# A change to a kernel

A Trainium2 kernel in Tile. Each change is traced through the code before it is run; then its result is given, and at the end why.

## The inputs

From the reference program:

~~~python
D_MODEL = 2048
BATCH = 1
SEQ = 256
DEPTH = 2
GRID_W = 64
CTX_LEN = 256
EPS = 1e-6
NA_HEADS = 16
NA_HEAD_DIM = 128
NA_WIDTH = NA_HEADS * NA_HEAD_DIM
NA_KH = 8
NA_KW = 16
SSD_HEAD_DIM = 64
SSD_WIDTH = D_MODEL
SSD_HEADS = SSD_WIDTH // SSD_HEAD_DIM
SSD_GROUPS = 8
SSD_HPG = SSD_HEADS // SSD_GROUPS
SSD_STATE = 128
SSD_CONV = 5
SSD_CHUNK = 128
SSD_XBC = SSD_WIDTH + 2 * SSD_GROUPS * SSD_STATE
SC_WIDTH = D_MODEL
SC_CONV = 3
MIX_WIDTH = NA_WIDTH + SSD_WIDTH
COL_Q = 0
COL_GATE_A = COL_Q + NA_WIDTH
COL_Z = COL_GATE_A + NA_WIDTH
COL_K = COL_Z + SSD_WIDTH
COL_V = COL_K + NA_WIDTH
COL_XBC = COL_V + NA_WIDTH
COL_DT = COL_XBC + SSD_XBC
EVEN_IN = COL_DT + 2 * SSD_HEADS
ODD_IN = 4 * SC_WIDTH
N_EVEN = (DEPTH + 1) // 2
N_ODD = DEPTH // 2
kernel_name = 'hybrid_natten_ssd_shortconv_dit'
_drawn_inputs = setup_inputs
def setup_inputs(seed: int = 0) -> dict:
    key = jax.random.key(seed)
    ks = jax.random.split(key, 21)
    nrm = jax.random.normal
    dt0 = jnp.exp(jax.random.uniform(ks[11], (N_EVEN, 2, SSD_HEADS), minval=float(np.log(1e-3)), maxval=float(np.log(1e-1))))
    return {
        'x': nrm(ks[0], (BATCH, SEQ, D_MODEL), jnp.float32),
        'c': nrm(ks[1], (BATCH, D_MODEL), jnp.float32),
        'ctx': nrm(ks[2], (BATCH, CTX_LEN, D_MODEL), jnp.float32),
        'c_ctx': nrm(ks[3], (D_MODEL,), jnp.float32),
        'ada_w': nrm(ks[4], (DEPTH, D_MODEL, 3 * D_MODEL), jnp.float32) * (0.5 * D_MODEL ** -0.5),
        'ada_b': nrm(ks[5], (DEPTH, 3 * D_MODEL), jnp.float32) * 0.02,
        'norm_g': 1.0 + 0.05 * nrm(ks[6], (DEPTH, D_MODEL), jnp.float32),
        'na_ssd_w_in': nrm(ks[7], (N_EVEN, D_MODEL, EVEN_IN), jnp.float32) * D_MODEL ** -0.5,
        'ssd_conv_w': nrm(ks[8], (N_EVEN, SSD_CONV, SSD_XBC), jnp.float32) * SSD_CONV ** -0.5,
        'ssd_conv_b': nrm(ks[9], (N_EVEN, SSD_XBC), jnp.float32) * 0.02,
        'ssd_a_log': jnp.log(jax.random.uniform(ks[10], (N_EVEN, 2, SSD_HEADS), minval=1.0, maxval=16.0)),
        'ssd_dt_bias': dt0 + jnp.log(-jnp.expm1(-dt0)),
        'ssd_d': 1.0 + 0.1 * nrm(ks[12], (N_EVEN, SSD_HEADS), jnp.float32),
        'ssd_norm_g': 1.0 + 0.05 * nrm(ks[13], (N_EVEN, SSD_WIDTH), jnp.float32),
        'q_norm_g': 1.0 + 0.05 * nrm(ks[14], (N_EVEN, NA_HEAD_DIM), jnp.float32),
        'k_norm_g': 1.0 + 0.05 * nrm(ks[15], (N_EVEN, NA_HEAD_DIM), jnp.float32),
        'na_rpb': nrm(ks[16], (N_EVEN, NA_HEADS, 2 * NA_KH - 1, 2 * NA_KW - 1), jnp.float32) * 0.1,
        'na_ssd_w_out': nrm(ks[17], (N_EVEN, MIX_WIDTH, D_MODEL), jnp.float32) * MIX_WIDTH ** -0.5,
        'sc_w_in': nrm(ks[18], (N_ODD, D_MODEL, ODD_IN), jnp.float32) * D_MODEL ** -0.5,
        'sc_conv_w': nrm(ks[19], (N_ODD, SC_CONV, SC_WIDTH), jnp.float32) * SC_CONV ** -0.5,
        'sc_w_out': nrm(ks[20], (N_ODD, SC_WIDTH, D_MODEL), jnp.float32) * SC_WIDTH ** -0.5,
    }
def setup_inputs(seed=0):
    import zlib
    import numpy as np
    out = dict(_drawn_inputs(seed))
    spreads = {}
    factors = {'ctx': 3.036,
     'ssd_conv_b': 8.0,
     'ssd_d': 7.602,
     'ssd_norm_g': 4.706,
     'q_norm_g': 8.0,
     'k_norm_g': 8.0,
     'na_rpb': 64.0}
    for name, (base, spread) in spreads.items():
        noise = np.random.default_rng([zlib.crc32(name.encode()), seed]).standard_normal(out[name].shape)
        drawn = base * np.exp(spread * noise) if base else spread * noise
        out[name] = jnp.asarray(drawn.astype(out[name].dtype))
    for name, factor in factors.items():
        out[name] = (out[name] * factor).astype(out[name].dtype)
    return out
~~~

## The kernel

This version passes the check below. Parts that the changes do not touch are left out, as marked.

~~~python
from collections import defaultdict, deque
from contextlib import ExitStack
import concourse.bass as bass
import concourse.tile as tile
from concourse import mybir
from concourse._compat import with_exitstack
F32 = mybir.dt.float32
F32R = mybir.dt.float32r
AF = mybir.ActivationFunctionType
ALU = mybir.AluOpType
AX = mybir.AxisListType
D = 2048
# ... lines 13 to 25 left out
for _name, _w in (("ident", 128), ("sel", 2), ("mhalf", 16), ("mid", 16), ("strip", 384), ("mask", 64)):
# ... lines 27 to 29 left out
class Plan:
    NAMES = {"PE": "PE", "DVE": "DVE", "Activation": "ACT", "Pool": "POOL", "SP": "SP"}
    RATE = 270.0
    def __init__(self):
        self.t = dict.fromkeys(("PE", "DVE", "ACT", "POOL", "SP"), 0.0)
# ... lines 35 to 37 left out
    def keys(self, ap):
        a, n = ap.ap, ap.tensor.name
        if type(ap.tensor).__name__ == "Tile" and not n.startswith("dram"):
            lo = ap.offset % a[0][0] if a[0][0] else ap.offset
# ... lines 42 to 45 left out
        hi = ap.offset + sum(abs(s) * (c - 1) for s, c in a)
        return [(n, u) for u in range(ap.offset // 256, hi // 256 + 1)]
    def ready(self, aps):
        return max((self.w[k] for a in aps for k in self.keys(a)), default=0.0)
# ... lines 50 to 55 left out
    def cost(self, e, op, i, ins, outs):
        n = max(self.size(a) for a in ins + outs)
        if e == "PE":
# ... lines 59 to 80 left out
    def add(self, b):
# ... lines 82 to 89 left out
        for k in ko:
            s = max(s, 0.0 if e == "PE" else self.w[k] + 60, self.r[k] + 60)
# ... lines 92 to 120 left out
def kernel_body(ctx: ExitStack, tc, x, cx, ada0, w0, adaT, w_in, w_out, sc_in, sc_out, rpb, small, const,
                       strict, rows, scr, out):
    nc = tc.nc
    PS = bass.MemoryType.PSUM
    sb = ctx.enter_context(tc.tile_pool(name="sb", bufs=1))
    pj = ctx.enter_context(tc.tile_pool(name="pj", bufs=1, space=PS))
    dr = ctx.enter_context(tc.tile_pool(name="dr", bufs=1, space=bass.MemoryType.DRAM))
    ctx.enter_context(tc.manual_schedule())
    V, S, G, T, DMA = nc.vector, nc.scalar, nc.gpsimd, nc.tensor, nc.sync
    DMA2 = nc.scalar
    plan = Plan()
    E = plan.add
    def st(shape, tag, dt=F32, name=None):
        return sb.tile(list(shape), dt, tag=tag, name=name or tag, bufs=1)
    def drt(shape, name):
        return dr.tile(list(shape), F32, name="dram_" + name)
# ... lines 137 to 156 left out
    def take(pool):
        b = min(pool, key=lambda a: plan.last[a.tensor.name])
# ... lines 159 to 161 left out
    two = lambda ap: ap.rearrange("p (a b) -> p a b", a=2)
    four = lambda ap: ap.rearrange("p (a b) -> p a b", a=4)
    def mm(o, l, r, start, stop):
        E(T.matmul(o, l, r, start=start, stop=stop, skip_group_check=True))
# ... lines 166 to 206 left out
    def may(task, hor, isurg):
# ... lines 208 to 216 left out
        now, t = plan.t["PE"], plan.t["ACT" if eng == "AQ" else eng]
        rdy = plan.ready(aps)
        if eng == "AQ":
            return t <= now + hor and rdy <= t
        if hor < 2000 and nb and sorted(plan.last[b.tensor.name] for b in free_b)[nb - 1] + 3000 > now:
            return False
        if hor < 2000:
            rdy += 4000 if eng == "PE" else 2000 if eng == "DVE" else 0
        if eng == "PE":
            if nb:
                rdy = max(rdy, sorted(plan.last[b.tensor.name] for b in free_b)[nb - 1])
# ... lines 228 to 255 left out
    def force(ok, qs=(urgent, side)):
        pump()
        while not ok():
            best = None
            for q in qs:
                for task in list(q):
# ... lines 262 to 271 left out
                    else:
                        if len(free_b) < nb:
                            continue
                        when_ = max(plan.t["ACT" if eng == "AQ" else eng], plan.ready(f))
# ... lines 276 to 294 left out
    when = lambda f: ("if", f, 0)
    sm = st([128, NSMALL], "small")
    E(DMA2.dma_start(sm[:, :NFIRST], small[:, :NFIRST]))
    cs_ = st([128, NCONST], "const")
    E(DMA2.dma_start(cs_[:, :CFIRST], const[:, :CFIRST]))
    P_ = lambda n: sm[:, _off[n][0]:_off[n][1]]
    C_ = lambda n: cs_[:, _coff[n][0]:_coff[n][1]]
    ident, strip, mask, mid, mhalf = C_("ident"), C_("strip"), C_("mask"), C_("mid"), C_("mhalf")
# ... lines 303 to 305 left out
    RAW, HL = {}, {}
# ... lines 307 to 311 left out
    def issue():
        while (loads or later) and (free_r or (loads and callable(loads[0]))):
# ... lines 314 to 316 left out
            if later and (not loads or (ngem[0] < loads[0][7] and len(RAW) - ngem[0] >= 5 - loads[0][7])):
                kind, key, w, r0, nb, c0, n = later.popleft()
                ngem[0] += 1
            elif loads:
                kind, key, w, r0, nb, c0, n, _ = loads.popleft()
# ... lines 322 to 325 left out
            if w is ada0 or w is w0 or w is adaT:
                E(DMA.dma_start(raw, w[r0]))
            else:
                E(DMA.dma_start(v, w[r0:r0 + nb * 128, c0:c0 + n].rearrange("(b p) c -> p b c", p=128)))
            RAW[key] = (raw, v)
    nw = [0]
    room = [2]
    def weight(w, r0, nb, c0, n):
        loads.append(("w", nw[0], w, r0, nb, c0, n, room[0]))
# ... lines 335 to 340 left out
    def split():
        k = pos["split"]
        raw, v = RAW.pop(k)
# ... lines 344 to 363 left out
        E(V.tensor_tensor(out=Lo, in0=v, in1=H.bitcast(F32), op=ALU.subtract))
# ... lines 365 to 367 left out
    def lows_try():
        while lows and not hold[0] and plan.ready([lows[0][1]]) <= max(plan.t["PE"], plan.t["DVE"]) + 200:
            low_part()
    def split_half(b):
        raw, v = RAW[0]
        H, Lo = (w[0].rearrange("p (b c) -> p b c", b=2) for w in (WH, WL))
        E(S.copy(H[:, b], v[:, b]))
        def rest():
            E(V.tensor_tensor(out=Lo[:, b], in0=v[:, b], in1=H[:, b].bitcast(F32), op=ALU.subtract))
            if b:
                RAW.pop(0)
# ... lines 379 to 384 left out
    def splits_try():
# ... lines 386 to 388 left out
        while free_w and pos["split"] in RAW:
            if plan.ready([RAW[pos["split"]][1]]) > max(plan.t["PE"], plan.t["ACT"]) + 300:
# ... lines 391 to 393 left out
    def use(ahead=0):
        k = pos["use"] + ahead
        while pos["split"] <= k:
            while pos["split"] not in RAW:
                issue()
                if pos["split"] not in RAW:
                    force(lambda: pos["split"] in RAW, (urgent, side, back))
# ... lines 401 to 420 left out
    def q_proj(w, c0, nc_, rows=D):
        room[0] = 2 if w is w_in and c0 >= COL_K else 1
        nb = 1024 // nc_
        for r0 in range(0, rows, nb * 128):
            if w is w_in and (COL_G <= c0 < COL_K or COL_C <= c0 < COL_DT):
                shifted.add(nw[0])
            weight(w, r0, nb, c0, nc_)
# ... lines 428 to 430 left out
    def later_loads():
        started[0] = True
        free_r[:] = [a for a in free_r if a.tensor.name not in spare_names]
        for q, blocks in enumerate(GEM):
            for h in range(2):
                for m in blocks:
                    later.append(("g", ("gem", m, h), adaT, 2 * m + h, 1, 0, 1024))
# ... lines 438 to 442 left out
    E(V.scalar_tensor_tensor(out=cth, in0=cth, scalar=1.0, in1=sm[:, 0:32], op0=ALU.add, op1=ALU.mult))
    csil = st([128, 32], "csil")
    E(V.tensor_scalar(out=csil, in0=cth, scalar1=0.5, scalar2=None, op0=ALU.mult))
# ... lines 446 to 454 left out
    loads.append(lambda: E(DMA.dma_start(sm[:, NFIRST:], small[:, NFIRST:])))
    loads.append(lambda: E(DMA.dma_start(cs_[:, CFIRST:], const[:, CFIRST:])))
# ... lines 457 to 482 left out
    for r0 in (0, 1024):
        weight(w_in, r0, 8, COL_DT, 64)
# ... lines 485 to 501 left out
    def rstd(o, s, n, eps, w):
        E(V.tensor_scalar(out=o, in0=s, scalar1=1.0 / n, scalar2=eps, op0=ALU.mult, op1=ALU.add))
        E(G.tensor_tensor(out=o, in0=o, in1=mhalf[:, :w], op=ALU.pow))
    XS = {}
    ssq = st([128, 16], "ssq")
    def x_load(t):
        src = x if t < 2 else cx
        r0 = (t % 2) * 128
        xt = xrow[t] if t < 2 else st([128, D], ("KT", "KL")[t % 2], name=f"x{t}")
        for q in range(0, 4, 2):
            E(DMA.dma_start(xt[:, q * 512:(q + 2) * 512], src[r0:r0 + 128, q * 512:(q + 2) * 512]))
# ... lines 513 to 517 left out
    E(V.tensor_scalar(out=bs1, in0=P_("ab0")[:, 16:32], scalar1=1.0, scalar2=None, op0=ALU.add))
    xnT = [st([128, 512], ("Bl", "Cl")[kb] if kb < 2 else f"hL{kb}", name=f"xm{kb}") for kb in range(KB)]
    rx = st([128, 4], "rx")
    def x_norm(t):
        yield when(lambda: 4 * t + 3 in XS and (t < 2 or ("h", 0, 0) in got))
# ... lines 523 to 533 left out
        E(V.tensor_reduce(out=rx[:, t:t + 1], in_=ssq[:, 4 * t:4 * t + 4], axis=AX.X, op=ALU.add))
# ... lines 535 to 542 left out
    def x_pair(k2, ts):
        yield W_("PE", *[XS[4 * t + k2 // 2] for t in ts], nb=1)
# ... lines 545 to 611 left out
    def ada_gen():
        bc = lambda ap: ap.unsqueeze(2).to_broadcast([128, 2, 2])
        for j in range(8):
            k2 = slice(2 * j, 2 * j + 2)
            for part, dst in ((0, A0), (1, S0)):
                if part and j in DOTS:
                    yield when(lambda: ("S", j) in got)
                    continue
                ps = None
                for q in range(4):
                    key = ("ada", j, part, q)
                    w_ = 2 if j == 0 else 4
                    if q % w_ == 0:
                        ks = [("ada", j, part, q + i) for i in range(w_)]
                        yield when(lambda: all(k in RAW for k in ks))
                        yield W_("PE", *[RAW[k][1] for k in ks], nb=0 if ps is not None else 1)
                    if ps is None:
                        ps = bank()
                    raw, v = RAW.pop(key)
# ... lines 631 to 637 left out
                yield W_("PE", Rt)
# ... lines 639 to 643 left out
                E(V.tensor_reduce(out=p2, in_=ps[:, 256:].rearrange("p (b g c) -> p b c g", b=2, c=32)[:, :, 0:2, :],
                                  axis=AX.X, op=ALU.add))
# ... lines 646 to 651 left out
            for ts in ((0, 1), (2,), (3,)) if j == 0 else ((0, 1, 2, 3),):
                yield when(lambda: all(("xm", t, j) in got for t in ts))
# ... lines 654 to 656 left out
                for kb in (2 * j, 2 * j + 1):
                    if j:
                        yield when(lambda: need[0] >= j or plan.t["DVE"] <= plan.t["PE"] + 600)
# ... lines 660 to 693 left out
    def part_gen(j, key, t, o, p):
        yield when(lambda: j == 0 or ("part", j - 1, key, t) in got)
# ... lines 696 to 702 left out
    mrow, crow = drt([2, D], "mrow"), drt([2, D], "crow")
# ... lines 704 to 708 left out
    def rows_out(col, dst, n=16):
        yield W_("PE", col, nb=1)
# ... lines 711 to 716 left out
        E(DMA2.dma_start(dst, rowt[:n, :]))
    in_rows = lambda r: r.rearrange("(b c) -> b c", c=128)
    def dot_gen():
        yield when(lambda: "crow" in got and all(("xm", t, 7) in got for t in (2, 3)) and need[0] >= 2)
        full = []
        for c in range(2):
            yield W_("SP", crow)
            full.append(st([128, D], ("KT", "KL")[c], name=f"full{c}"))
            E(DMA.dma_start(full[c], crow[c].partition_broadcast(128)))
        part_ = statk.rearrange("p (b c h) -> p b c h", b=4, c=2)
        for j in DOTS:
            for q in range(4):
                yield when(lambda: ("dot", j, q) in RAW)
                raw = RAW["dot", j, q][0]
                yield when(lambda: need[0] >= j or plan.ready([raw]) + 2000 <= plan.t["DVE"])
                for c, o in enumerate((csb, raw)):
                    yield W_("DVE", raw, full[c])
                    E(V.tensor_tensor_reduce(out=o, in0=raw, in1=full[c][:, (q % 2) * 1024:(q % 2) * 1024 + 1024], scale=1.0,
                                             scalar=0.0, op0=ALU.mult, op1=ALU.add,
                                             accum_out=part_[:, q // 2, c, q % 2:q % 2 + 1]))
                RAW.pop(("dot", j, q))
                give_raw(raw)
                issue()
            k2 = slice(2 * j, 2 * j + 2)
            yield W_("DVE", statk)
            S_ = S0[:, k2, :]
# ... lines 743 to 748 stand in the diff
        yield when(lambda: ("S", DOTS[-1]) in got)
        for q, blocks in enumerate(GEM):
            for h in range(2):
# ... lines 752 to 761 stand in the diff
                    issue()
            yield W_("DVE", gp)
            p2 = lambda lo, n: (gp[:, 0, lo:lo + n], gp[:, 1, lo:lo + n])
            if q == 1:
                a, b = p2(16, 32)
                o = M1.rearrange("p r b -> p (r b)")
                E(V.tensor_tensor(out=o, in0=a, in1=b, op=ALU.add))
                E(V.tensor_tensor(out=o, in0=o, in1=P_("ab1")[:, 0:32], op=ALU.add))
            else:
                a, b = p2(0 if q == 0 else 48, 16)
                E(V.tensor_tensor(out=a, in0=a, in1=b, op=ALU.add))
                E(V.tensor_tensor(out=a, in0=a, in1=P_("ab0" if q == 0 else "ab1")[:, 32:48], op=ALU.add))
                yield from rows_out(a, in_rows(mrow[q // 2]))
            n_back[0] = (3, 11.5, 15)[q]
    spawn(back, gemv_gen())
    hold[0] = True
    spawn(urgent, x_gen(0), 1)
    spawn(urgent, ada_gen(), 2, 1)
    spawn(urgent, x_gen(1), 1)
    spawn(side, dot_gen())
    psQ = None
    def rows_(j, key, t, ps, HLo, first, last):
# ... lines 784 to 800 left out
    for j in range(8):
        need[0] = j
        if j == 1:
            plan.RATE = 360.0
# ... lines 805 to 828 left out
            for k in range(3):
                used()
            psB0 = banks(2)
            b_part(j)
        else:
            for key in "KVQ":
                HLo = use()
                for t in range(2 if key == "Q" else 4):
                    if key == "Q":
                        rows_(j, key, t, psQ[t], HLo, False, j == 7)
                    else:
                        kv(j, key, t, HLo)
                used()
            b_part(j)
    force(lambda: all(("part", 7, key, t) in got for key in "KV" for t in range(4)), (urgent,))
    plan.RATE = Plan.RATE
    KT, KL = st([128, 4, 512], "KT", F32R), st([128, 4, 512], "KL", F32R)
    cwh = st([128, 160], "cwh")
    E(V.tensor_scalar(out=cwh, in0=P_("cw"), scalar1=0.5, scalar2=None, op0=ALU.mult))
    cbh = st([128, 32], "cbh")
    E(V.tensor_scalar(out=cbh, in0=P_("cb"), scalar1=0.5, scalar2=None, op0=ALU.mult))
    st([128, 48], "scwh")
    gqk = st([128, 1], "gqk")
    E(V.scalar_tensor_tensor(out=gqk, in0=P_("qg"), scalar=float(128 ** -0.5), in1=P_("kg"), op0=ALU.mult, op1=ALU.mult))
    vd = drt([256, 512], "vd")
    for b_ in bias:
        E(G.memset(b_.rearrange("p a b -> p (a b)")[:, 128:544], 0.0))
    dcol = P_("dcol")
    mixd = drt([32, 128, 256], "mixd")
    mH = [None] * 32
    def put_mix(i, o):
        if free_rows[0] > i % 16:
            yield W_("ACT", o)
            hl = st([128, 2, 256], f"hH{i}" if i < 16 else f"hL{i - 16}", F32R, name=f"mix{i}")
            E(S.copy(hl[:, 0], o))
            yield W_("DVE", hl[:, 0])
            E(V.tensor_tensor(out=hl[:, 1], in0=o, in1=hl[:, 0].bitcast(F32), op=ALU.subtract))
            mH[i] = hl
            give(free_h, o)
            return
        yield W_("AQ", o)
        E(DMA2.dma_start(mixd[i], o))
        give(free_h, o)
        written.add(i)
    written = set()
    attn = [0]
    def turn_v(t):
        for r in range(2):
            yield W_("SP", Vt[:, t, :])
            E(DMA.dma_start(vd.rearrange("(c r) n -> c r n", r=4)[:, 2 * t + r, :], Vt[64 * r:64 * r + 64, t, :]))
    def turned_v(a):
        yield W_("SP", vd)
        E(DMA.dma_start(Vt[:, 0:2, :], vd.rearrange("(t p) n -> p t n", p=128)))
# ... lines 882 to 886 left out
    def kq_gen(key, a, ps, nt, stat, dst, low, banked):
# ... lines 888 to 906 left out
        yield when(lambda: not (attn[0] < 8 * (a if key else 0)))
        for hp in (0, 2):
            yield W_("PE", kns[0], kns[1], nb=1)
# ... lines 910 to 915 left out
            hh = slice(hp, hp + 2)
            if key == "K":
# ... lines 918 to 920 left out
                dh_, dl_ = (x_[:, hh, :].rearrange("p h (k c) -> p h k c", k=4)[:, :, 0::3, :] for x_ in (dst, low))
                E(S.copy(dh_, i))
                yield W_("DVE", dst[:, hh, :])
                E(V.tensor_tensor(out=dl_, in0=i, in1=dh_.bitcast(F32), op=ALU.subtract))
            else:
                if hp:
                    give(free_t, kns[0], kns[1])
                i, dh_, dl_ = pt, dst[:, hh, :].rearrange("p h c -> p (h c)"), low[:, hh, :].rearrange("p h c -> p (h c)")
                E(S.mul(dh_, i, gqk))
                yield W_("DVE", dst[:, hh, :])
                E(V.scalar_tensor_tensor(out=dl_, in0=i, scalar=gqk, in1=dh_.bitcast(F32), op0=ALU.mult, op1=ALU.subtract))
            give(free_b, pt)
        for t in range(2, nt):
            yield W_("PE", kns[t], nb=1)
# ... lines 935 to 945 left out
    def v_gen(a, ps):
        yield when(lambda: not (attn[0] < 8 * a))
# ... lines 948 to 950 left out
            E(V.tensor_copy(Vt[:, t, :], ps[t]) if on_dve else S.copy(Vt[:, t, :], ps[t]))
            give(free_b, ps[t])
            if t == 1:
                for k in range(2):
                    yield from turn_v(k)
        yield from turned_v(a)
    def silu2_gen(key, a, ps, dst, ok):
        yield when(lambda: ok())
        for b in range(2):
            yield W_("ACT", ps[b])
            th = tmp()
            E(S.activation(th, ps[b], AF.Tanh, scale=0.5))
            yield W_("DVE", th)
            E(V.scalar_tensor_tensor(out=dst[:, 2 * b:2 * b + 2, :].rearrange("p b c -> p (b c)"), in0=th, scalar=1.0,
                                     in1=ps[b], op0=ALU.add, op1=ALU.mult))
            give(free_t, th)
            give(free_b, ps[b])
        got.add((key, a))
    BLOCKS = ((1, 2, slice(0, 256)), (2, 3, slice(0, 256)), (0, 0, slice(0, 160)), (3, 1, slice(96, 256)))
    PHL, VHL = [], [st([128, 4, 128], f"V{k}", F32R) for k in "HL"]
    s4s = [st([128, 8], f"s4_{k}") for k in range(4)]
    def head_gen(a, h):
        hd = 4 * a + h
# ... lines 974 to 984 stand in the diff
        sps = {}
        span = lambda qt: slice(96 * qt, 96 * qt + 416)
        def score(qt):
            ps = bank()
            o = slice(qt * 128, (qt + 1) * 128)
            k_ = span(qt)
            mm(ps[:, :416], QT[:, h, o], KT[:, h, k_], True, False)
            mm(ps[:, :416], QT[:, h, o], KL[:, h, k_], False, False)
            mm(ps[:, :416], QL[:, h, o], KT[:, h, k_], False, True)
            return ps
        def top(qt, ps):
# ... lines 996 to 1002 stand in the diff
            give(free_b, ps)
            E(V.tensor_scalar(out=s4[:, 2 + qt:3 + qt], in0=s4[:, qt:qt + 1], scalar1=-1.0, scalar2=None, op0=ALU.mult))
            yield W_("ACT", sp, s4)
            E(S.activation(sc, sc, AF.Exp, bias=s4[:, 2 + qt:3 + qt], scale=1.0, accum_out=s4[:, 4 + qt:5 + qt]))
        def scale_(qt):
            sp = sps[qt]
            E(V.reciprocal(s4[:, 6 + qt:7 + qt], s4[:, 4 + qt:5 + qt]))
            parts = ((sp[:, 0:416], sp[:, 0:416]),) if qt == 0 else ((sps[0][:, 480:512], sp[:, 96:128]),
                                                                      (sp[:, 128:512], sp[:, 128:512]))
            for o_, i_ in parts:
                E(V.tensor_scalar(out=o_, in0=i_, scalar1=s4[:, 6 + qt:7 + qt], scalar2=0.5, op0=ALU.mult, op1=ALU.mult))
        def trans(qt):
            pt = bank()
            for kt in range(3 if qt == 0 else 4):
                i_ = sps[0][:, 384:512] if qt and kt == 0 else sps[qt][:, kt * 128:(kt + 1) * 128]
                turn(pt[:, kt * 128:(kt + 1) * 128], i_)
            if qt:
                give(free_t, *[sps[k] for k in range(2)])
            return pt
        def parts_(ap, qt):
            f = ap.rearrange("p a b -> p (a b)")
            if qt == 0:
                return [(ap[:, 0:3, 0:128], slice(0, 384), 3)]
            edge = bass.AP(tensor=f.tensor, offset=f[:, 128:].offset, ap=[f.ap[0], [736, 2], [1, 32]])
            return [(ap[:, 1:4, 128:256], slice(128, 512), 3), (edge, None, 2)]
        def of(pt, sl, n):
            if sl is None:
                return bass.AP(tensor=pt.tensor, offset=pt.offset, ap=[pt.ap[0], [96, 2], [1, 32]])
            return pt[:, sl].rearrange("p (a b) -> p a b", a=n)
        yield when(lambda: ("K", a) in got and ("Q", a) in got)
        yield ("grow", 2, 0)
        yield W_("PE", KL[:, h, :], QL[:, h, :], nb=1)
# ... lines 1035 to 1037 left out
        yield W_("PE", nb=1)
# ... lines 1039 to 1045 left out
        yield when(lambda: hd < 1 or ("pv", hd - 1) in got)
# ... lines 1047 to 1050 left out
        for qt in range(2):
            yield W_("PE", sps[qt], nb=1)
            pt = trans(qt)
            yield W_("ACT", pt)
            hs_, ls_ = parts_(PH, qt), parts_(PL, qt)
            for o_, sl, n in hs_:
                E(S.copy(o_, of(pt, sl, n)))
            yield W_("DVE", *[o_ for o_, _, _ in hs_])
            for (o_, sl, n), (l_, _, _) in zip(hs_, ls_):
                E(V.tensor_tensor(out=l_, in0=of(pt, sl, n), in1=o_.bitcast(F32), op=ALU.subtract))
            give(free_b, pt)
        yield ("cap", 0, 0)
        yield when(lambda: ("V", a) in got and ("G", a) in got)
        yield ("grow", 0, 1)
        yield W_("ACT", Vt)
        VH, VL = VHL
        vh = Vt[:, :, h * 128:(h + 1) * 128]
        E(S.copy(VH, vh))
        yield W_("DVE", VH)
        E(V.tensor_tensor(out=VL, in0=vh, in1=VH.bitcast(F32), op=ALU.subtract))
        yield W_("PE", PL, VL, nb=1)
        po = bank()
        for i, (kt, vt, q_) in enumerate(BLOCKS):
            mm(two(po)[:, :, q_], VH[:, vt], PHL_[:, :, kt, q_], i == 0, False)
            mm(po[:, q_], VL[:, vt], PH[:, kt, q_], False, i == 3)
        got.add(("pv", hd))
        yield W_("ACT", po)
        o = half()
        rows4 = lambda ap: ap.rearrange("p (r c) -> p r c", r=4)
        cols4 = lambda ap: ap.rearrange("p (c r) -> p r c", r=4)
        E(S.copy(rows4(o), cols4(po[:, 256:])))
        yield W_("DVE", o)
        E(V.tensor_tensor(out=rows4(o), in0=cols4(po[:, :256]), in1=rows4(o), op=ALU.add))
        give(free_b, po)
        E(V.tensor_tensor(out=o, in0=o, in1=gt[:, h, :], op=ALU.mult))
        attn[0] += 2
# ... lines 1087 to 1093 stand in the diff
        tt, rw = tmp(), half()
        E(DMA.dma_start(rw[:, :128], rows[0].partition_broadcast(128)))
        yield W_("ACT", ps)
        E(S.copy(tt, ps))
        give(free_b, ps)
        yield W_("PE", tt, nb=1)
        pt = bank()
        for t in range(4):
            turn(pt[:, t * 128:(t + 1) * 128], tt[:, t * 128:(t + 1) * 128])
        yield W_("ACT", pt)
        vm, s2m = half(), half()
        vf, s2 = vm, s2m
        e, s = tt[:, :256], tt[:, 256:]
        v4 = four(vm)
        p4 = four(pt)
        E(S.copy(v4, p4[:, :, 64:]))
        yield W_("DVE", vm)
        E(V.tensor_tensor(out=v4, in0=p4[:, :, :64], in1=v4, op=ALU.add))
        give(free_b, pt)
        E(V.tensor_tensor(out=v4, in0=v4, in1=per(rw[:, :64]), op=ALU.add))
        yield W_("ACT", vm)
        E(S.activation(rw[:, 64:128], rw[:, 64:128], AF.Exp))
        E(S.activation(e, vf, AF.Abs))
        E(S.activation(e, e, AF.Exp, scale=-1.0))
        yield W_("DVE", tt)
        E(V.tensor_scalar(out=s, in0=e, scalar1=2.0, scalar2=None, op0=ALU.add))
        E(V.reciprocal(s, s))
        yield W_("DVE", tt)
        E(V.tensor_tensor(out=s, in0=s, in1=e, op=ALU.mult))
        E(V.tensor_tensor(out=s2, in0=s, in1=s, op=ALU.mult))
        E(V.tensor_scalar(out=e, in0=s2, scalar1=1.0 / 17, scalar2=None, op0=ALU.mult))
# ... lines 1125 to 1128 left out
        E(V.scalar_tensor_tensor(out=e, in0=e, scalar=1.0, in1=s, op0=ALU.add, op1=ALU.mult))
        E(V.tensor_scalar(out=vf, in0=vf, scalar1=0.0, scalar2=None, op0=ALU.max))
        E(V.scalar_tensor_tensor(out=vf, in0=e, scalar=2.0, in1=vf, op0=ALU.mult, op1=ALU.add))
        E(V.scalar_tensor_tensor(out=four(s2m), in0=v4, scalar=-1.0, in1=per(rw[:, 64:128]), op0=ALU.mult, op1=ALU.mult))
        dtm, dam, ha, hm = v4, four(s2m), s2m, vm
        E(V.tensor_copy(dtl, dtm[:, 0:2, :]))
        sS = rw
        yield W_("SP", s2m)
        E(DMA.dma_start(two(sS), strict))
        yield W_("PE", ha, sS, nb=1)
        pb = bank()
        pc = pb.rearrange("p (t c) -> p t c", t=8)
        sS2 = two(sS)
        mm(pc[:, 0:2, f], U, dam[:, 0:2, f], True, True)
        mm(pc[:, 0:2, b], L, dam[:, 0:2, b], False, True)
        for i, d_, lo in ((0, f, 0), (1, b, 1)):
            mm(pc[:, 2, d_], sS2[:, i, :], dam[:, lo, d_], False, True)
        t0 = plan.t["PE"]
        yield when(lambda: plan.t["PE"] > t0 + 2500)
        for i, d_ in ((0, f), (1, b)):
            mm(pc[:, 4:6, d_], sS2[:, i, :], dam[:, 2:4, d_], False, True)
        for d_, o, q in ((f, slice(3, 5), slice(0, 4, 3)), (b, slice(3, 6, 2), slice(1, 3))):
            mm(pc[:, o, d_], ONES, dam[:, q, d_], False, True)
        yield W_("DVE", pb)
        E(V.tensor_copy(csl, pc[:, 0:2, :]))
        E(V.tensor_scalar(out=ncs, in0=csl, scalar1=-1.0, scalar2=None, op0=ALU.mult))
        E(S.activation(wl, pc[:, 2, :], AF.Exp))
        E(S.activation(ebc, pc[:, 3, :], AF.Exp))
        E(S.activation(wst, pc[:, 4:6, :], AF.Exp))
        give(free_b, pb)
        E(V.tensor_tensor(out=wl[:, f], in0=wl[:, f], in1=dtm[:, 0, f], op=ALU.mult))
        E(V.tensor_tensor(out=wl[:, b], in0=wl[:, b], in1=dtm[:, 1, b], op=ALU.mult))
        E(V.tensor_tensor(out=wst, in0=wst, in1=dtm[:, 2:4, :], op=ALU.mult))
        give(free_h, hm, ha, sS)
        yield W_("PE", csl, nb=1)
        pr = bank()
        for t in range(2):
            turn(pr[:64, t * 128:(t + 1) * 128], csl[:, t, :])
        rw = tt
        yield W_("DVE", pr)
        E(V.tensor_copy(rw[:64, 0:256], pr[:64, :256]))
        yield W_("ACT", rw[:64, 0:256])
# ... lines 1171 to 1178 stand in the diff
        p3 = ps.rearrange("p (s t) -> p s t", s=nseg)
        yield W_("ACT", ps)
        E(S.activation(acc_, p3, AF.Identity, bias=cbh[:, ch:ch + 1], scale=cwh[:, 64 + ch:64 + ch + 1]))
        for k in (0, 1, 3, 4):
            yield W_("DVE", acc_)
            s = k - 2
            do = acc_[:, :, max(0, -s):256 - max(0, s)]
            di = p3[:, :, max(0, s):256 - max(0, -s)]
            E(V.scalar_tensor_tensor(out=do, in0=di, scalar=cwh[:, 32 * k + ch:32 * k + ch + 1], in1=do, op0=ALU.mult,
                                     op1=ALU.add))
        yield W_("ACT", acc_)
        E(S.activation(th, acc_, AF.Tanh))
        yield W_("DVE", th)
    def conv_end(acc_, th, o):
        E(V.scalar_tensor_tensor(out=o, in0=th, scalar=1.0, in1=acc_, op0=ALU.add, op1=ALU.mult))
    ssd_done = [0]
    Btm = [None]
    def make_b(s, ps):
        bts = []
        for i in range(2):
            bt, th = tmp(), tmp()
            b3, t3 = two(bt), two(th)
            yield from conv(ps[i], 16 + 2 * s + i, 2, b3, t3)
            if i == 0:
                yield when(lambda: not (ssd_done[0] < 2 * s))
# ... lines 1204 to 1207 left out
            bts.append(bt)
        for i in range(2):
            b3 = two(bts[i])
            yield W_("PE", bts[i], nb=1)
# ... lines 1212 to 1221 left out
    def make_c(s, ps):
        yield when(lambda: not (ssd_done[0] < 2 * s))
# ... lines 1224 to 1231 left out
    def make_x(s, gi, ps):
        xf = []
        for b in range(2):
            xt, th = tmp(), tmp()
            yield from conv(ps[b], 4 * s + 2 * gi + b, 2, two(xt), two(th))
            give(free_b, ps[b])
            conv_end(two(xt), two(th), two(xt))
# ... lines 1239 to 1241 left out
        yield when(lambda: ("B", s) in got and ("C", s) in got and "dt" in got and ssd_done[0] >= 2 * s)
        yield ("grow", 5, 0)
        if True:
            g = 2 * s + gi
            xw, xwl = [tmp(), tmp()], tmp()
            for b in range(2):
                i = 2 * gi + b
                yield W_("PE", xf[b], nb=1)
# ... lines 1250 to 1257 left out
                sub = lambda q: two(q)[:, :, b * 128:(b + 1) * 128].rearrange("p d (h c) -> p d h c", h=2)
# ... lines 1259 to 1265 left out
            yield W_("PE", xw[0], xw[1], nb=1)
            ph = bank()
            for t in range(2):
                mm(ph, Btm[0][:, gi, t, :], xw[t], t == 0, t == 1)
            give(free_t, *xw)
            h0t = tmp()
            yield W_("ACT", ph)
            E(S.copy(h0t, ph))
            give(free_b, ph)
            yield W_("PE", xwl, nb=1)
            p1 = bank()
            for d_ in range(2):
                mm(p1[:, d_ * 256:(d_ + 1) * 256], Btm[0][:, gi, 2 + d_, :], xwl[:, d_ * 256:(d_ + 1) * 256], d_ == 0, True)
            give(free_t, xwl)
            h1t = tmp()
            yield W_("DVE", p1, h0t)
            for d_ in range(2):
                E(V.tensor_tensor(out=h1t[:, d_ * 256:(d_ + 1) * 256].rearrange("p (h c) -> p h c", h=4),
                                  in0=h0t[:, d_ * 256:(d_ + 1) * 256].rearrange("p (h c) -> p h c", h=4),
                                  in1=ebc[:, d_ * 32 + 4 * g:d_ * 32 + 4 * g + 4].unsqueeze(2).to_broadcast([128, 4, 64]),
                                  op=ALU.mult))
            E(V.tensor_tensor(out=h1t, in0=p1, in1=h1t, op=ALU.add))
            give(free_b, p1)
            for b in range(2):
                i = 2 * gi + b
# ... lines 1291 to 1299 stand in the diff
                    for c in range(2):
                        hs = h0t if c == d_ else h1t
                        mm(pin[:, d_ * 256 + c * 128:d_ * 256 + (c + 1) * 128], hs[:, d_ * 256 + b * 128:d_ * 256 + (b + 1) * 128],
                           Cl[:, gi, c * 128:(c + 1) * 128], d_ == 0 and c == 0, True)
                yield W_("DVE", pin, Et)
                E(V.tensor_tensor(out=Et, in0=pin, in1=Et, op=ALU.mult))
                give(free_b, pin)
                yield W_("DVE", Et)
                E(V.scalar_tensor_tensor(out=yi[:, i, :], in0=xf[b][:, 0:256], scalar=dcol[:, 4 * s + i:4 * s + i + 1],
                                         in1=Et[:, 0:256], op0=ALU.mult, op1=ALU.add))
                E(V.tensor_tensor(out=yi[:, i, :], in0=yi[:, i, :], in1=Et[:, 256:512], op=ALU.add))
                give(free_t, Et, xf[b])
            give(free_t, h0t, h1t)
        got.add(("X", s, gi))
    def group_gen(s, gi):
        g = 2 * s + gi
        yield when(lambda: all(k in got for k in (("X", s, 0), ("X", s, 1), ("Z", s))))
        yield W_("PE", Bl, Cl, nb=1)
        pcb = bank()
        for c in range(2):
            cc = slice(c * 128, (c + 1) * 128)
            mm(pcb[:, cc], Bl[:, gi, cc], Cl[:, gi, cc], c == 0, True)
        CB = tmp()
        yield W_("DVE", pcb)
        bc = lambda ap: ap.unsqueeze(1).to_broadcast([128, 2, 128])
        for k, m in ((0, U), (1, L)):
            E(V.tensor_tensor(out=two(CB[:, k * 256:(k + 1) * 256]), in0=two(pcb[:, :256]), in1=bc(m), op=ALU.mult))
        give(free_b, pcb)
        ys, sqs, Ds, both_rows = [], [], [], []
        for b in range(2):
            yield W_("SP", csr)
# ... lines 1331 to 1338 stand in the diff
                rw = rows[hh]
                Dm, M = rw[:, 0:256], rw[:, 256:512]
                yield W_("ACT", rw)
                for c in range(2):
                    cc = slice(c * 128, (c + 1) * 128)
                    E(S.activation(M[:, cc], M[:, cc], AF.Identity, bias=ncs[:, c, 32 + h:33 + h], scale=1.0))
                yield W_("DVE", M)
                for c in range(2):
                    cc = slice(c * 128, (c + 1) * 128)
                    E(V.scalar_tensor_tensor(out=Dm[:, cc], in0=Dm[:, cc], scalar=csl[:, c, h:h + 1], in1=M[:, cc],
                                             op0=ALU.subtract, op1=ALU.min))
                yield W_("ACT", Dm)
                E(S.activation(Dm, Dm, AF.Exp))
                for c in range(2):
                    cc = slice(c * 128, (c + 1) * 128)
                    E(S.activation(M[:, cc], CB[:, 256 + c * 128:256 + (c + 1) * 128], AF.Copy,
                                   scale=dtl[:, c, 32 + h:33 + h]))
                yield W_("DVE", M)
                for c in range(2):
                    cc = slice(c * 128, (c + 1) * 128)
                    E(V.scalar_tensor_tensor(out=M[:, cc], in0=CB[:, cc], scalar=dtl[:, c, h:h + 1], in1=M[:, cc],
                                             op0=ALU.mult, op1=ALU.add))
                yield W_("DVE", M, Dm)
                o = rows[0][:, hh * 256:hh * 256 + 256]
# ... lines 1363 to 1368 left out
        yield W_("PE", Ds[3], nb=1)
        py = bank()
        for b in range(2):
            for c in range(2):
                for hh in range(2):
                    c0 = (2 * gi + b) * 128 + hh * 64
                    mm(py[64 * hh:64 * hh + 64, b * 256 + c * 128:b * 256 + (c + 1) * 128], xtm[:, c, c0:c0 + 64],
                       Ds[2 * b + hh][:, c * 128:(c + 1) * 128], b == 0 and c == 0, True)
# ... lines 1377 to 1391 left out
        E(V.tensor_tensor(out=sqs[0], in0=sqs[0], in1=sqs[1], op=ALU.add))
        give(free_h, sqs[1])
        yield ("cap", 0, 3)
        yield W_("PE", sqs[0], nb=1)
# ... lines 1396 to 1402 left out
        E(V.tensor_scalar(out=r2, in0=pst[:, 0:2], scalar1=1.0 / 256, scalar2=4 * EPS, op0=ALU.mult, op1=ALU.add))
        give(free_b, pst)
        E(G.tensor_tensor(out=r2, in0=r2, in1=mhalf[:, :2], op=ALU.pow))
        yield W_("PE", r2, nb=1)
# ... lines 1407 to 1423 left out
    def do_g(a, nxt, leave=False):
        psG = banks(2)
        proj(512, 256, psG, nxt, leave)
        spawn(urgent, silu2_gen("G", a, psG, gt, lambda: attn[0] >= 8 * a and (a or ("K", 0) in got)), 1)
# ... lines 1428 to 1449 left out
    for k in range(2):
        W, _ = use()
# ... lines 1452 to 1486 left out
    def mix_gen(ip):
        pair = (2 * ip, 2 * ip + 1)
        yield when(lambda: all(i in written or mH[i] is not None for i in pair) and free_rows[0] > (2 * ip + 1) % 16)
# ... lines 1490 to 1495 left out
        m3 = two(mx)
        E(DMA2.dma_start(m3[:, :n], mixd[i0:i0 + n].rearrange("b p c -> p b c")))
# ... lines 1498 to 1516 left out
    def res_gen(k, c0, ps):
        cols = slice(c0, c0 + 512)
        yield when(lambda: n_back[0] >= 3)
        yield W_("SP", mrow[0:1])
        g2 = []
        for t in range(2):
            yield when(lambda: at[0] >= 9 + 3 * t or k in passed)
            gb, xr = tmp(), tmp()
            E(DMA.dma_start(gb, mrow[0, cols].partition_broadcast(128)))
            E(DMA.dma_start(xr, x[t * 128:(t + 1) * 128, cols]))
            g2.append((gb, xr))
        for t in range(2):
            gb, xr = g2[t]
            yield when(lambda: x1 and (k in passed or ("rows", k, t) in got) and (k < 3 or t == 0 or "first" in got))
# ... lines 1531 to 1550 left out
    def turn_gen():
        yield when(lambda: n_back[0] >= 11.5 and attn[0] == 32 and ssd_done[0] == 8)
# ... lines 1553 to 1556 left out
        E(V.scalar_tensor_tensor(out=A1, in0=M1[:, 1], scalar=1.0, in1=P_("g1"), op0=ALU.add, op1=ALU.mult))
        for kp in range(0, KB, 2):
            yield when(lambda: ("x1", kp // 4) in got and (kp < 8 or len(passed) == 4))
            yield W_("PE", x1[0][:, kp * 128:(kp + 2) * 128], x1[1][:, kp * 128:(kp + 2) * 128], nb=1)
# ... lines 1561 to 1564 left out
            if kp == 14:
                yield when(lambda: ("h1", 7, 0) in got)
# ... lines 1567 to 1577 left out
    def norm_gen():
        yield when(lambda: all(("sq", k, 1) in got for k in range(3)))
        yield W_("DVE", ss1)
        E(V.tensor_reduce(out=s3, in_=ss1[:, :, 0:3], axis=AX.X, op=ALU.add))
        E(V.tensor_scalar(out=s3, in0=s3, scalar1=D * EPS, scalar2=None, op0=ALU.add))
        rb = []
        hls = {}
        def factor(t):
            yield when(lambda: ("sq", 3, t) in got)
# ... lines 1587 to 1591 left out
            E(G.tensor_tensor(out=r, in0=r, in1=mhalf[:, :1], op=ALU.pow))
        def ahead():
            if free_w and pos["split"] in RAW:
# ... lines 1595 to 1606 left out
        def spread(t):
            r = r1[:, t:t + 1]
            yield W_("PE", r, nb=0 if t else 1)
# ... lines 1610 to 1629 left out
        def pair(kp):
            yield when(lambda: ("turn", kp + 1) in got)
# ... lines 1632 to 1653 left out
        yield when(lambda: ("sq", 3, 1) in got)
# ... lines 1655 to 1691 left out
    for ns in ((0, 512), (1024,), (1536,)):
        pss = [banks(2) for n in ns]
        for ip in range(16):
# ... lines 1695 to 1702 left out
            if hold[0]:
# ... lines 1704 to 1709 left out
                if free_w and pos["split"] in RAW:
# ... lines 1711 to 1751 left out
    ud = [drt([258, 512], f"u{i}") for i in range(4)]
# ... lines 1753 to 1755 left out
    def ordered(k, gen):
        yield when(lambda: seq[0] == k)
# ... lines 1758 to 1764 left out
    def over(rows_, b):
        yield W_("PE", *rows_, nb=1)
# ... lines 1767 to 1778 left out
    def hv_gen(i, ps):
# ... lines 1780 to 1787 left out
        if i == 0:
            E(V.memset(wr[0][:2], 0.0))
            yield W_("SP", wr[0])
            for d in ud:
                z = d[0:1, :]
                E(DMA.dma_start(bass.AP(tensor=z.tensor, offset=z.offset, ap=[[257 * 512, 2], [1, 512]]), wr[0][:2]))
        yield W_("SP", *u, *wr)
        for t in range(2):
            E(DMA.dma_start(ud[i][1 + 128 * t:129 + 128 * t, :], u[t]))
        for k in range(3):
            E(DMA.dma_start(wr[k], scr[k, i * 512:(i + 1) * 512].partition_broadcast(128)))
        for t in range(2):
            yield W_("SP", *cg, ud[i])
            for k in range(2):
                E(DMA.dma_start(cg[k], ud[i][128 * t + 2 * k:128 * t + 2 * k + 128, :]))
# ... lines 1803 to 1856 left out
    def fin_gen(n, ps):
        cols = slice(n * 512, (n + 1) * 512)
        yield when(lambda: n_back[0] >= 15)
        gb, o = tmp(), tmp()
        yield W_("SP", mrow[1:2])
        E(DMA.dma_start(gb, mrow[1, cols].partition_broadcast(128)))
        for t in range(2):
            if t:
                o = tmp()
            yield when(lambda: n < 3 or (3, t) in at)
# ... lines 1867 to 1871 left out
            E(DMA.dma_start(out[t * 128:(t + 1) * 128, cols], o))
# ... lines 1873 to 1890 left out
        at.append((3, t))
        pump()
    force(lambda: not urgent, (urgent,))
_INS = ['x', 'cx', 'ada0', 'w0', 'adaT', 'w_in', 'w_out', 'sc_in', 'sc_out', 'rpb', 'small', 'const', 'strict', 'rows', 'scr']
def kernel(**inputs):
    import numpy as np
    import concourse.bacc as bacc
    from concourse.bass_utils import run_bass_kernel_spmd
    f = lambda n: np.asarray(inputs[n])
    chan = lambda v: np.asarray(v).reshape(-1, 128).T
    def col(v):
        o = np.zeros((128, 1), np.float32)
        o[:v.size, 0] = v.ravel()
        return o
    small = np.concatenate([
        chan(f('c')), chan(f('c_ctx')), chan(f('norm_g')[0]), chan(f('ada_b')[0]), chan(f('norm_g')[1]), chan(f('ada_b')[1]),
        chan(f('ssd_conv_w')[0]), chan(f('ssd_conv_b')[0]), chan(f('ssd_norm_g')[0]), col(f('q_norm_g')), col(f('k_norm_g')),
        chan(f('sc_conv_w')[0]), col(f('ssd_dt_bias')), col(f('ssd_a_log')),
        chan(np.repeat(f('ssd_d')[0], 64))], axis=1)
    j = np.arange(128)
    qc, kc = j // 4 + 32 * np.arange(2)[:, None], np.arange(64)
    start = np.clip(qc - 8, 0, 48)[:, :, None]
    ok = np.where((kc >= start) & (kc < start + 16), 0, -1e30).astype(np.float32)
# ... lines 1914 to 1920 stand in the diff
    const = np.concatenate([
        np.eye(128, dtype=np.float32), one((j[:, None] % 32) == np.arange(2)[None]), np.full((128, 16), -0.5, np.float32),
        ok[0, :, 32:40], ok[1, :, 24:32], le, o, le.T, ok[0, :, :32], ok[1, :, 32:]], axis=1)
    strict = np.stack([lt.T, lt], axis=1)
    ada0 = np.stack([f('ada_w')[0][q * 512:(q + 1) * 512, b + j * 256:b + j * 256 + 256].reshape(4, 128, 256).transpose(1, 0, 2)
                     for j in range(8) for b in (2048, 0) for q in range(4)]).reshape(64, 128, 1024)
    w0 = np.stack([f('na_ssd_w_in')[0][j * 256:j * 256 + 256, c:c + 512].reshape(2, 128, 512).transpose(1, 0, 2)
                   for j in range(8) for c in (COL_K, COL_V, COL_Q)]).reshape(24, 128, 1024)
    for j in (4, 5, 7):
        for q in range(4):
            k0, c0 = (q % 2) * 1024, j * 256 + (q // 2) * 128
            ada0[8 * j + 4 + q] = f('ada_w')[0][k0:k0 + 1024, c0:c0 + 128].T
    adaT = np.concatenate([f('ada_w')[0][:, 4096:], f('ada_w')[1]], axis=1).reshape(2, 1024, 64, 128).transpose(2, 0, 3, 1)
    adaT = adaT.reshape(128, 128, 1024)
    arr = {
        'x': f('x')[0], 'cx': f('ctx')[0], 'ada0': ada0, 'w0': w0, 'adaT': adaT, 'w_in': f('na_ssd_w_in')[0],
        'w_out': f('na_ssd_w_out')[0], 'sc_in': f('sc_w_in')[0], 'sc_out': f('sc_w_out')[0], 'rpb': table,
        'small': small, 'const': const, 'strict': strict,
        'rows': np.concatenate([f('ssd_dt_bias')[0].reshape(1, 64), f('ssd_a_log')[0].reshape(1, 64)], axis=1),
        'scr': f('sc_conv_w')[0]}
    nc = bacc.Bacc("TRN2", target_bir_lowering=False, num_devices=1, dynamic_dma_scratch_size=1024)
    arrays, args = {}, []
    for n in _INS:
        a = np.ascontiguousarray(arr[n])
# ... lines 1945 to 1950 left out
    return r.results[0]["out_0"].reshape(1, 256, D)
~~~

## The check

Each version is built for the chip and then run in the instruction-level simulator with its race detector on. The run must end, and the outputs must be finite and agree with the reference within bounds. A version can fail by a data race, a semaphore race, a deadlock, NaN or inf, wrong values, a read of memory that it has not written, or a refusal by the build. The simulator fills memory that was never written with NaN and refuses most reads of bytes that still belong to an earlier tile. Tile gives a tile its slot at its first write; tiles of one tag take their slots in the order in which the code first writes them, while other ready work may be reordered; a deadlock over slots is found when the kernel is built. The race detector takes semaphore waits and drains, with what follows from them, as order. Queue order serves between TensorE's matmuls and transposes, except in the row-tile case below; on another engine it does not order a compute instruction's write after an earlier compute instruction's read, whatever the distance. It also counts as data races, when nothing orders them, two engines on one PSUM bank and 32-partition quadrant, reads included; two matmuls from different row tiles of one tiling mode into one bank and quadrant; and two Pool instructions in which different Q7 cores both read or both write the same 16 partitions, the cores being counted from each operand's start partition. A wait on an engine's compute instruction covers its earlier compute instructions. Most reads of SBUF or PSUM bytes last written under another tensor's name are refused, padding included.

## Change 1, to the kernel above

~~~diff
--- before.py
+++ after.py
@@ -743,6 +743,7 @@
             E(V.tensor_reduce(out=S_, in_=part_[:, 0:2], axis=AX.X, op=ALU.add))
             E(V.tensor_tensor(out=S_, in0=S_, in1=P_("ab0")[:, k2].unsqueeze(2).to_broadcast([128, 2, 2]), op=ALU.add))
             got.add(("S", j))
+    n_dot = [0]
     def gemv_gen():
         yield from rows_out(csil, crow.rearrange("r (b c) -> (r b) c", c=128), 32)
         got.add("crow")
@@ -752,10 +753,11 @@
                 yield W_("SP", crow, csb)
                 E(DMA.dma_start(csb, crow[0, h * 1024:(h + 1) * 1024].partition_broadcast(128)))
                 for m in blocks:
-                    yield when(lambda: ("gem", m, h) in RAW and plan.ready([RAW["gem", m, h][0]]) + 1500 <= plan.t["DVE"])
+                    yield when(lambda: ("gem", m, h) in RAW and (n_dot[0] < plan.t["PE"] / 9600.0 - 22 or plan.ready([RAW["gem", m, h][0]]) + 1500 <= plan.t["DVE"]))
                     yield W_("DVE", RAW["gem", m, h][0], csb)
                     raw, _ = RAW.pop(("gem", m, h))
                     ngem[0] -= 1
+                    n_dot[0] += 1
                     E(V.tensor_tensor_reduce(out=raw, in0=raw, in1=csb, scale=1.0, scalar=0.0, op0=ALU.mult, op1=ALU.add,
                                              accum_out=gp[:, h, m:m + 1]))
                     give_raw(raw)
@@ -974,11 +976,10 @@
         bt, s4 = bias[hd % 2], s4s[hd % 4]
         yield when(lambda: hd < 2 or ("pv", hd - 2) in got)
         yield W_("SP")
-        bf = bt.rearrange("p a b -> p (a b)")[:, :672]
-        for o_, c_, n_ in ((0, 0, 128), (304, 128, 64), (544, 192, 128)):
-            E(DMA.dma_start(bf[:, o_:o_ + n_], rpb[hd, :, c_:c_ + n_]))
+        bf = bt.rearrange("p a b -> p (a b)")[:, :736]
+        E(DMA.dma_start(bass.AP(tensor=bf.tensor, offset=bf.offset, ap=[bf.ap[0], [304, 3], [1, 128]]), rpb[hd]))
         yield W_("DVE", bt)
-        for o_, m_ in ((0, mask[:, 0:32]), (304, mid), (544, mask[:, 32:64])):
+        for o_, m_ in ((0, mask[:, 0:32]), (304, mid), (608, mask[:, 32:64])):
             n_ = m_.shape[-1]
             bv = bf[:, o_:o_ + 4 * n_].rearrange("p (c r) -> p c r", r=4)
             E(V.tensor_tensor(out=bv, in0=bv, in1=m_.unsqueeze(2).to_broadcast([128, n_, 4]), op=ALU.add))
@@ -996,7 +997,7 @@
             sp = sps[qt] = tmp()
             if qt == 0:
                 E(V.memset(sp[:, 416:480], 0.0))
-            b_ = bass.AP(tensor=bf.tensor, offset=bf[:, 336 * qt:].offset, ap=[bf.ap[0], [128, 2], [1, 208]])
+            b_ = bass.AP(tensor=bf.tensor, offset=bf[:, 336 * qt:].offset, ap=[bf.ap[0], [128 + 64 * qt, 2], [1, 208]])
             sc = sp[:, span(qt)]
             E(V.tensor_tensor_reduce(out=two(sc), in0=two(ps[:, :416]), in1=b_, scale=1.0,
                                      scalar=-3.0e38, op0=ALU.add, op1=ALU.max, accum_out=s4[:, qt:qt + 1]))
@@ -1087,7 +1088,7 @@
         yield from put_mix(hd, o)
     dtl, csl, wst, wl = st([128, 2, 64], "dtl"), st([128, 2, 64], "csl"), st([128, 2, 64], "wst"), st([128, 64], "wl")
     ncs, ebc = st([128, 2, 64], "ncs"), st([128, 64], "ebc")
-    csr, exr = drt([64, 256], "csr"), drt([64, 256], "exr")
+    csr, exr = drt([32, 2, 256], "csr"), drt([32, 2, 256], "exr")
     def dt_gen(ps):
         f, b = slice(0, 32), slice(32, 64)
         per = lambda ap: ap.unsqueeze(1).to_broadcast([128, 4, 64])
@@ -1171,8 +1172,10 @@
         E(S.activation(rw[:64, 256:512], pr[:64, :256], AF.Exp))
         give(free_b, pr)
         yield W_("AQ", rw)
-        E(DMA2.dma_start(csr, rw[:64, 0:256]))
-        E(DMA2.dma_start(exr, rw[:64, 256:512]))
+        for d_ in range(2):
+            E(DMA2.dma_start(csr[:, d_, :], rw[32 * d_:32 * d_ + 32, 0:256]))
+        for d_ in range(2):
+            E(DMA2.dma_start(exr[:, d_, :], rw[32 * d_:32 * d_ + 32, 256:512]))
         give(free_t, rw)
         got.add("dt")
     def conv(ps, ch, nseg, acc_, th):
@@ -1291,9 +1294,8 @@
                 yield W_("SP", exr)
                 Et = tmp()
                 for hh in range(2):
-                    e0 = exr[4 * g + 2 * b + hh, :]
-                    E(DMA.dma_start(two(Et)[64 * hh:64 * hh + 64],
-                                    bass.AP(tensor=e0.tensor, offset=e0.offset, ap=[[0, 64], [32 * 256, 2], [1, 256]])))
+                    e0 = exr[4 * g + 2 * b + hh]
+                    E(DMA.dma_start(Et[64 * hh:64 * hh + 64], e0.rearrange("d t -> (d t)").partition_broadcast(64)))
                 yield W_("PE", h1t, nb=1)
                 pin = bank()
                 for d_ in range(2):
@@ -1331,8 +1333,8 @@
             rows = []
             for hh in range(2):
                 rw = tmp()
-                r0 = csr[4 * g + 2 * b + hh, :]
-                E(DMA.dma_start(two(rw), bass.AP(tensor=r0.tensor, offset=r0.offset, ap=[[0, 128], [32 * 256, 2], [1, 256]])))
+                r0 = csr[4 * g + 2 * b + hh]
+                E(DMA.dma_start(rw, r0.rearrange("d t -> (d t)").partition_broadcast(128)))
                 rows.append(rw)
             for hh in range(2):
                 h = 4 * g + 2 * b + hh
@@ -1914,7 +1916,8 @@
     kr, qr = np.arange(4), j % 4
     pick = lambda q, cols: f('na_rpb')[0][:, (kr - qr[:, None] + 7)[:, None, :],
                                           (np.clip(cols - qc[q][:, None], -15, 15) + 15)[:, :, None]].reshape(16, 128, -1)
-    table = np.concatenate([pick(0, kc[:32]), pick(0, kc[32:40]), pick(1, kc[24:32]), pick(1, kc[32:])], axis=2)
+    table = np.concatenate([pick(0, kc[:32]), pick(0, kc[32:40]), pick(1, kc[24:32]), np.zeros((16, 128, 64), np.float32),
+                            pick(1, kc[32:])], axis=2).reshape(16, 128, 3, 128)
     one = lambda m: m.astype(np.float32)
     le, lt = one(j[:, None] <= j[None]), one(j[:, None] < j[None])
     o = np.ones((128, 128), np.float32)
~~~

### Trace

1. The hunks, in order.
- `n_dot = [0]`: a Python counter, no device memory.
- `gemv_gen`: the `when` on `("gem", m, h)` gains an alternative and `n_dot[0] += 1`. It touches the emission time of the DVE reduce on `raw`, `csb`, `gp`.
- `head_gen` load: the view `bf` grows from 672 to 736 columns. Three DMAs become one with `[304, 3], [1, 128]` from `rpb[hd]`. The third mask add moves from 544 to 608.
- `top`: the step between the halves of `b_` becomes `128 + 64 * qt`.
- `csr`, `exr`: DRAM shape [64, 256] becomes [32, 2, 256].
- `dt_gen`: two stores become four, each from 32 partitions of `rw`.
- `make_x`: the `Et` load reads `exr[head]` flat, broadcast to 64 partitions.
- `group_gen`: the `rw` load reads `csr[head]` flat, broadcast to 128 partitions.
- Host `table`: 64 zero columns are inserted and the shape becomes (16, 128, 3, 128).

2. Can the reduce in `gemv_gen` now run before its weight has landed? The condition reads `key in RAW and (A or B)`, so `RAW.pop` still finds its entry. `RAW[key]` is set in `issue` after `DMA.dma_start(raw, w[r0])` has been emitted. The DMA write is therefore traced before the DVE read, and Tile derives the wait from that order. `plan.ready` is only a time estimate. The added alternative can only make the condition true sooner, so the generator cannot stall on it. The order of `csb` load, reduces and `give_raw` inside the generator is untouched.

3. Table width. `pick` yields 4 values per key column. `kc[:32]` gives 128, `kc[32:40]` 32, `kc[24:32]` 32, the zeros 64, `kc[32:]` 128. The sum is 384 = 3 × 128, matching the reshape. Piece 0 is the first local block, piece 1 is 32 + 32 values followed by 64 zeros, piece 2 is the last local block.

4. The bias DMA. The destination `[bf.ap[0], [304, 3], [1, 128]]` writes columns 0:128, 304:432 and 608:736. The runs are disjoint, so no element is named twice. Partitions come from dim 0 only. Source and destination are both 128 × 3 × 128 fp32 with no cast, which is legal from SP. The allocation of `bias` is left out, so whether a row holds 736 columns cannot be read; the diff does not change it.

5. The mask adds. `mask[:, 0:32]` has `n_ = 32` and covers 0:128. `mid` is 16 wide and covers 304:368. `mask[:, 32:64]` covers 608:736. All three read bytes that the DMA of step 4 wrote. Columns 368:432 receive zeros over the zeros of the memset, so their value is the same.

6. Reads in `top`, `qt = 0`. The offset is 0 and the step 128, so the halves are 0:208 and 128:336. `span(0)` is keys 0:416. Key 384 is element 384 − 208 = 176 of the second half, column 128 + 176 = 304, the start of the middle piece. Writers: DMA for 0:128, memset for 128:304, DMA for 304:336. Every byte has a writer.

7. Reads in `top`, `qt = 1`. The offset is 336 and the step 192, so the halves are 336:544 and 528:736. `span(1)` is keys 96:512. The second half starts at key 304, and key 384 is element 80, column 528 + 80 = 608. The last local block is thus aligned with its new place. Keys 304:384 need a zero bias from columns 528:608.

Who writes 528:608? The only clearing line is unchanged:
`E(G.memset(b_.rearrange("p a b -> p (a b)")[:, 128:544], 0.0))`.
It ends at 544. In the passing code the second half was 464:672, with 464:544 from this memset and 544:672 from the DMA `(544, 192, 128)`. That DMA piece and its mask add have moved to 608. The table of writers is now:
- 0:128 DMA
- 128:304 memset
- 304:432 DMA
- 432:544 memset
- 544:608 none
- 608:736 DMA

The 64 inserted zeros land at 368:432, not at 544:608. No printed line writes columns 544:608 of either bias tile.

8. Running the heads. For `hd = 0` (`bias[0]`), `top(0)` is clean. `top(1)` issues `V.tensor_tensor_reduce(..., in1=b_, ...)`, which reads 544:608 on all 128 partitions, 256 bytes each. `hd = 1` does the same on `bias[1]`. A middle head such as 8 and the last head 15 reuse the tiles, and no trip fills the gap. The read does not depend on the schedule. If those bytes belong to an earlier tile of a shared tag, the read is refused. If they were never written they hold NaN. The left-out allocation decides which of the two cases holds.

9. `csr` and `exr` stores. Row `32 * d_ + h` of `rw` goes to `[h, d_, :]`. For `d_ = 0` partitions 0:32 are read and for `d_ = 1` partitions 32:64, all inside the `rw[:64]` that `tensor_copy` and the `Exp` wrote. Each side is 32 × 256 fp32. The two halves together fill all 16384 elements of each DRAM tile. `give(free_t, rw)` and `got.add("dt")` follow all four stores, so later readers and the next writer of `rw` are traced after them.

10. `exr` and `csr` loads. The index `4 * g + 2 * b + hh` runs from 0 (`g = 0, b = 0, hh = 0`) through 19 (`g = 4, b = 1, hh = 1`) to 31 (`g = 7`), inside the 32 rows. `d t -> (d t)` merges step 256 × 2 with step 1 × 256 into one run of 512. The old pattern fetched rows `h` and `32 + h` into columns 0:256 and 256:512, and the new one delivers the same values in the same columns. `Et[64 * hh:64 * hh + 64]` is 64 × 512 and `rw` is 128 × 512, both equal to their broadcast sources. The Trainium skill, "DMA: Bandwidth & Descriptors", allows a source to repeat, and warns that a DMA reading what another DMA wrote needs the completion wait. Here the loads are emitted after `"dt" in got`, through `make_x` and through the `("X", s, ·)` keys, so Tile has the stores on record when it places that wait.

11. Space. The DRAM tiles keep their size and no SBUF or PSUM tile is added. No wait is removed with the two dropped bias DMAs, since the mask adds depend on the one that remains.

12. Weighing. Steps 2 to 6 and 9 to 11 close. A refusal at build is possible only if the unseen `bias` row is shorter than 736 columns, and the printed lines do not show that. The fault of step 7 is certain on every schedule and is met at `top(1)` of head 0. The forecast is a failure on the read of unwritten bias columns 544:608, with NaN in the scores as the second most likely report.

Verdict before the run: it reads memory that it has not written, or goes out of bounds (chance of passing: 4 in 100).

### Result

The version read memory that it had not written, or went out of bounds.

~~~text
RuntimeError: Attempt to read data for sbuf tensor bias0_158 (id: 69) accessed memory that's partially uninitialized
~~~

## Trying a fix

Step 7 found this fault: the message's `bias0_158`, "partially uninitialized", is likely `bias[0]`, whose columns 544:608 have no writer. A repair has to supply zeros there, and the one-time memset does it for both tiles without another instruction.

~~~diff
--- before.py
+++ after.py
@@ -855,5 +855,5 @@
     vd = drt([256, 512], "vd")
     for b_ in bias:
-        E(G.memset(b_.rearrange("p a b -> p (a b)")[:, 128:544], 0.0))
+        E(G.memset(b_.rearrange("p a b -> p (a b)")[:, 128:608], 0.0))
     dcol = P_("dcol")
     mixd = drt([32, 128, 256], "mixd")
~~~

The memset now ends where the last run of the bias DMA begins, so 0:736 has a writer throughout, and 528:608 is the zero bias that `top(1)` needs. No later head overwrites it. No tile or instruction is added. What remains is risk from the left-out width of `bias` and from the new `csr` and `exr` layout, which the first run may not have reached; both look sound. Chance of passing: 90 in 100.

The patched version passed the check.

The run confirms that columns 544:608 of the bias rows lacked a writer and that 736 columns are accepted; the patched version was not run on a chip. The patch cures the fault and keeps the whole change; it only widens the range of the one-time memset. A second `G.memset` over 544:608 would serve too. That `bias0_158` is `bias[0]` rested on a left-out allocation. The `csr` and `exr` hunks passed only together with the rest.

## Why change 1 failed

The deciding rule, that bytes must be written before they are read, comes from the check; the missing writer comes from the code. Before the change the same memset sufficed, because the second half for `qt = 1` was 464:672 and the DMA piece `(544, 192, 128)` began where the memset ended.

A chip would be harmed too (not run): the code adds whatever those columns hold to the scores of keys 320:384 before `AF.Exp`.

The trace in hindsight. Step 7 decided it, by listing the writers of the bias row, and step 8 placed the read at `top(1)` of head 0, which fits the message, though the message names no instruction.

Steps 4, 8 and 12 left two doubts to the left-out allocation of `bias`. The runs settle both: the build accepted the 736-column view, and the read was refused as uninitialized before any NaN was reported. The patched version differs from the failing one only in the memset range, so in the simulator the hunks of steps 2, 9 and 10 raised no failure.

To carry over. When a change moves where a DMA piece lands inside a tile that a one-time memset partly clears, list the writer of every column that the new read pattern covers and compare it with the bounds of the unchanged memset.
